# A change to a kernel

A Trainium2 kernel in raw Bass. Each change is traced through the code before it is run; then its result is given, and at the end why.

## The inputs

From the reference program:

~~~python
D_MODEL = 1024
BATCH = 1
SEQ = 128
DEPTH = 1
DEC_BATCH = 1
DEC_SEQ = 512
PAST_LEN = 256
GRID_W = 64
D_MIX = D_MODEL
D_RWKV = D_MIX // 2
D_CONV = D_MIX - D_RWKV
HEAD_DIM = 64
N_RWKV_HEADS = D_RWKV // HEAD_DIM
CONV_WIDTH = 31
LORA_W = 64
LORA_A = 64
LORA_G = 128
N_GROUPS = 4
N_EXP_PER_GROUP = 8
N_EXPERTS = N_GROUPS * N_EXP_PER_GROUP
TOP_K = 2
D_EXPERT = 256
N_MOD = 6
RMS_EPS = 1e-6
LN_EPS = 1e-5
GN_EPS = 64e-5
SHIFT_COLS = 3 * D_RWKV + LORA_W + LORA_A
IN_COLS = SHIFT_COLS + LORA_G + 2 * D_CONV
kernel_name = 'hymba_rwkv7_conformer_hmoe_diffusion_step'
~~~

The reference program's inputs, by name, type and shape:

~~~text
x_prompt: float32 [1, 128, 1024]
x_sample: float32 [1, 512, 1024]
state_rwkv: float32 [1, 1, 2, 8, 64, 64]
c: float32 [1, 1024]
c_ctx: float32 [1024]
ada_w: float32 [1, 1024, 6144]
ada_b: float32 [1, 6144]
norm1_g: float32 [1, 1024]
w_in: float32 [1, 1024, 2816]
tshift_mu: float32 [1, 2, 1664]
decay_w0: float32 [1, 2, 512]
decay_lora_b: float32 [1, 2, 64, 512]
iclr_a0: float32 [1, 2, 512]
iclr_lora_b: float32 [1, 2, 64, 512]
key_k: float32 [1, 2, 512]
key_a: float32 [1, 2, 512]
bonus_r_k: float32 [1, 2, 8, 64]
gate_lora_b: float32 [1, 128, 512]
gn_g: float32 [1, 512]
gn_b: float32 [1, 512]
conv_dw_w: float32 [1, 31, 512]
conv_dw_b: float32 [1, 512]
conv_ln_g: float32 [1, 512]
conv_ln_b: float32 [1, 512]
w_out: float32 [1, 1024, 1024]
norm2_g: float32 [1, 1024]
router_group_w: float32 [1, 1024, 4]
router_group_b: float32 [1, 4]
router_expert_w: float32 [1, 1024, 32]
router_expert_b: float32 [1, 32]
expert_w_gate: float32 [1, 32, 1024, 256]
expert_w_up: float32 [1, 32, 1024, 256]
expert_w_down: float32 [1, 32, 256, 1024]
final_norm_g: float32 [1024]
~~~

## The kernel

This version passes the check below. Parts that the changes do not touch are left out, as marked.

~~~python
from contextlib import ExitStack
import concourse.bass as bass
from concourse import mybir
F32 = mybir.dt.float32
I32 = mybir.dt.int32
U32 = mybir.dt.uint32
ALU = mybir.AluOpType
ACT = mybir.ActivationFunctionType
AX_X = mybir.AxisListType.X
P = 128
D = 1024
KD = D // P
TP, TS = 128, 512
T = TP + TS
TILES = T // P
# ... lines 16 to 22 left out
NEXP, NGRP, EPG, DE = 32, 4, 8, 256
# ... lines 24 to 29 left out
CT = T + 15
# ... lines 31 to 46 left out
class Chain:
    def __init__(self, eng, sem):
        self.eng, self.sem, self.n = eng, sem, 0
    def __call__(self, ins):
        self.n += 1
        ins.then_inc(self.sem, 1)
        self.eng.wait_ge(self.sem, self.n)
    def announce(self, ins, sem, n):
        ins.then_inc(sem, 1)
        self.eng.wait_ge(sem, n)
def build(nc, ins, consts, pos, outs):
    ctx = ExitStack()
    with ctx:
        def sem(name):
            return ctx.enter_context(nc.semaphore(name))
# ... lines 62 to 64 left out
        arena = ctx.enter_context(nc.sbuf_tensor("arena", [P, ARENA], F32))
        psum = [ctx.enter_context(nc.psum_tensor(f"bank{i}", [P, 512], F32)) for i in range(8)]
        def view(off, *shape):
            n = 1
            for s in shape:
                n *= s
            v = arena[:, off:off + n]
            if len(shape) == 2:
                v = v.rearrange("p (a b) -> p a b", b=shape[1])
            if len(shape) == 3:
                v = v.rearrange("p (a b c) -> p a b c", b=shape[1], c=shape[2])
            return v
# ... lines 77 to 79 left out
            def take(self, *shape):
                n = 1
                for s in shape:
                    n *= s
                off = self.at
                self.at += n
                assert self.at <= self.end, (self.at, self.end)
                return view(off, *shape)
# ... lines 88 to 95 left out
        def const(name):
            return cst[:, COFF[name]:COFF[name] + dict(CONSTS)[name]]
        ident, headones, ones = const("ident"), const("headones"), const("ones")
# ... lines 99 to 139 left out
        NADA, NWIN = 3, 5
# ... lines 141 to 150 left out
        regt = Region(wbase, wbase + 2 * D)
        adab, modblk = regt.take(2, 512), regt.take(2, 512)
        condP = view(set1_end, KD, 32)
        regh = Region(set1_at, set1_end)
        hT = regh.take(KD, T)
        wring = regh.take(NWIN, KD, P)
# ... lines 157 to 166 stand in the diff
        d_self, a_self, g_self = sem("vector_step"), sem("scalar_step"), sem("pool_step")
        s_silu, s_gst = sem("cond_silu_done"), sem("gate_sigmoids_stored")
        s_rowsT = sem("rows_transposed")
# ... lines 170 to 192 left out
        def ada_load(m):
            sp = nc.sync
            if m >= NADA:
                sp.wait_ge(s_adamm, m - NADA + 1)
            sp.dma_start(adaw[:, m % NADA], ins["ada_w"][m]).then_inc(s_adaw[m % NADA], 16)
            if m >= 4:
# ... lines 199 to 202 left out
                sp.dma_start(adab[0:2, m % 2],
                             ins["ada_b"][0:1, m * 512:(m + 1) * 512].broadcast_to([2, 512])).then_inc(s_adab[m % 2], 16)
# ... lines 205 to 207 left out
        def sp_front():
            sp = nc.sync
            sp.dma_start(cst, consts).then_inc(s_const, 16)
            sp.dma_start(crow[0:8, :], ins["c_ctx"].rearrange("(k p) -> k p", p=P)).then_inc(s_rows, 16)
            sp.dma_start(crow[8:16, :], ins["c"][0].rearrange("(k p) -> k p", p=P)).then_inc(s_rows, 16)
# ... lines 213 to 239 left out
        def z_taken_by_scalar(chain, n):
# ... lines 241 to 243 left out
            if kind == "ca":
                act.wait_ge(s_zeva, n)
                act.sem_inc(s_zeva, 1)
                return
            act.wait_ge(s_zmm, n + 1)
            if kind == "gate":
                chain(nc.scalar.activation(gbuf[:, 0:HALF], lo[:, 0:HALF], ACT.Sigmoid))
                nc.scalar.activation(gbuf[:, HALF:T], hi[:, 0:HALF], ACT.Sigmoid).then_inc(s_zeva, 1)
# ... lines 252 to 264 left out
            nc.scalar.activation(dst[:, ZS:ZS + HALF - TP], lo[:, TP:HALF], ACT.Copy).then_inc(s_zeva, 1)
        def act_front():
# ... lines 267 to 286 left out
            act.dma_start(lorab[0:64], ins["decay_lora_b"][0].rearrange("o l c -> l o c")).then_inc(s_lora, 16)
            act.dma_start(lorab[64:128], ins["iclr_lora_b"][0].rearrange("o l c -> l o c")).then_inc(s_lora, 16)
            act.wait_ge(s_rows, ROWS_ALL)
            nc.scalar.activation(crow[0:16, :], crow[0:16, :], ACT.Silu).then_inc(s_silu, 1)
# ... lines 291 to 309 left out
            for k in range(4):
                for c, cols in enumerate((slice(0, P), slice(P, T))):
                    ins_ = nc.scalar.activation(hT[:, k, cols], hT[:, k, cols], ACT.Identity,
                                                bias=modcol[:, 0, 2 * k + c:2 * k + c + 1],
                                                scale=modcol[:, 1, 2 * k + c:2 * k + c + 1])
# ... lines 315 to 320 left out
        def mod_block(chain, m):
            dve, i = nc.vector, m - 4
            dve.wait_ge(s_modT, m + 1)
            dve.wait_ge(s_adab[m % 2], 16 * (i // 2 + 1))
# ... lines 325 to 328 left out
        def z_taken_by_vector(chain, n):
# ... lines 330 to 332 left out
            if kind in ("gate", "cb"):
                dve.sem_inc(s_zevd, 1)
# ... lines 335 to 409 left out
        def ada_block(m):
            pe = nc.tensor
            pe.wait_ge(s_adaw[m % NADA], 16 * (m // NADA + 1))
# ... lines 413 to 446 left out
        def pe_front():
# ... lines 448 to 453 left out
            nc.tensor.transpose(psum[3][:, at:at + 16], crow[0:16, :], ident[0:16, 0:16]).then_inc(s_rowsT, 1)
# ... lines 455 to 487 left out
        def current(z, seg):
            d, _, off, n, _ = seg
            return z[:, off:off + n][:, ::-1] if d else z[:, off:off + n]
        def previous(z, seg):
            d, _, off, n, _ = seg
# ... lines 493 to 575 left out
        for _ev, _u, _ in order("pe"):
# ... lines 577 to 604 left out
        def sp_mix():
            sp = nc.sync
            for ev, u, i in order("sp"):
# ... lines 608 to 642 left out
                elif ev == "final":
# ... lines 644 to 646 left out
                    sp.dma_start(gateb, ins["gate_lora_b"][0]).then_inc(s_gateb, 16)
# ... lines 648 to 657 left out
        def act_mix(chain):
            act = nc.scalar
            for ev, u, i in order("act"):
# ... lines 661 to 666 left out
                if ev == "xl":
                    act.wait_ge(s_zeva, ZDONE[12])
                    act.wait_ge(s_zevd, ZDONE[12])
                    for d in range(2):
                        for n, (off, ln, at) in enumerate([(ZP, TP, 0), (ZS, TS, TP)]):
                            seg = (d, 0, off, ln, 0)
                            c = PAR["mu"] + 13 * d + 12
                            chain.announce(nc.scalar.activation(xlora[:, d, at:at + ln], previous(zlora, seg), ACT.Copy,
                                                                scale=par[:, c:c + 1]), s_xlA, 2 * d + n + 1)
# ... lines 676 to 681 left out
                if ev in ("shift_r", "shift_k", "shift_v"):
# ... lines 683 to 687 left out
                    X = (XR, XK, VP[:, C:])[m]
# ... lines 689 to 711 left out
                elif ev == "square":
                    act.wait_ge(s_shiftD, 3 * u + 2)
                    for n, s in enumerate(segs):
                        ins_ = nc.scalar.activation(T0[:, s[4]:s[4] + s[3]], XK[:, s[4]:s[4] + s[3]], ACT.Square,
                                                    scale=pcol("kk", s[0], s[1]))
# ... lines 717 to 778 left out
        def dve_mix(chain):
# ... lines 780 to 784 left out
            for ev, u, i in order("dve"):
# ... lines 786 to 822 left out
                elif ev in ("shift_r", "shift_k", "shift_v"):
                    m = ("shift_r", "shift_k", "shift_v").index(ev)
                    X = (XR, XK, VP[:, C:])[m]
# ... lines 826 to 1011 left out
        def pe_mix():
            pe = nc.tensor
            for ev, u, i in order("pe"):
# ... lines 1015 to 1157 left out
                elif ev == "final":
                    pe.wait_ge(s_ST, step_at(u, 1) + u + 2)
                    for a in range(8):
                        mm = nc.tensor.transpose(psum[6 + a // 4][0:64, (a % 4) * P:(a % 4 + 1) * P],
                                                 ST[:, 0, a, :], ident)
                    mm.then_inc(s_fin, 1)
        EXPERT = 3 * 2048
        NB = 5
# ... lines 1166 to 1178 stand in the diff
        rstd = regs.take(CT)
        g1b, gain2, sh2b = regs.take(2, D), regs.take(2, D), regs.take(2, D)
        h2 = regs.take(D)
        xtmp, xsq, sq_pos = regs.take(D), regs.take(D), regs.take(D)
        rw_, rw_e, rb = regs.take(KD, 4), regs.take(KD, 32), regs.take(36)
        h2T = view(zbase + 3 * PAIRS * ZT + ZT, KD, P)
        routing = Region(ebuf[NB - 1], ebuf[NB - 1] + 4 * CT + 3 * CT)
        h2d = dram("tokens_for_experts", [T, D])
        slots = dram("slots", [NSLOT * P, 4], I32)
        yexp = dram("expert_rows", [2 * T, D])
# ... lines 1189 to 1203 left out
        def sp_out():
# ... lines 1205 to 1212 left out
            sp.dma_start(rw_, ins["router_group_w"][0].rearrange("(k p) n -> p k n", p=P)).then_inc(s_rw, 16)
            sp.dma_start(rw_e, ins["router_expert_w"][0].rearrange("(k p) n -> p k n", p=P)).then_inc(s_rw, 16)
            sp.dma_start(rb[:, 0:4], ins["router_group_b"].broadcast_to([P, 4])).then_inc(s_rw, 16)
            sp.dma_start(rb[:, 4:36], ins["router_expert_b"].broadcast_to([P, 32])).then_inc(s_rw, 16)
            for i in range(TILES):
                sp.dma_start(x2[:, i], tok_src(i)).then_inc(s_x2in, 16)
            for c in range(2):
                for dst, m in ((g1b, 2), (sh2b, 3), (gain2, 4)):
# ... lines 1221 to 1241 stand in the diff
            pe.wait_ge(s_finc, 1)
            for j in range(PAIRS + 1):
                if j < PAIRS:
# ... lines 1245 to 1392 left out
        def act_out(chain):
# ... lines 1394 to 1416 left out
            for j in range(4):
                act.wait_ge(s_cn, j + 1)
                g, b_ = PAR["clg"] + j, PAR["clb"] + j
                chain.announce(nc.scalar.activation(conv[:, j], conv[:, j], ACT.Silu, bias=par[:, b_:b_ + 1],
                                                  scale=par[:, g:g + 1]), s_mixc, j + 1)
            for i in range(TILES):
# ... lines 1423 to 1432 left out
                act.dma_start(h2d[i * P:(i + 1) * P, :], h2).then_inc(s_h2st, 16)
# ... lines 1434 to 1438 left out
        oh = routing.take(2, TILES, 32)
        ohg = routing.take(TILES, 4)
        sel, seq_ = routing.take(TILES, 32), routing.take(TILES, 32)
        both, base = routing.take(TILES, 32), routing.take(TILES + 1, 32)
        pick = routing.take(2, TILES, 32)
        iot = routing.take(32)
        mx, mn = routing.take(2, TILES), routing.take(2, TILES)
# ... lines 1446 to 1452 stand in the diff
        ent = routing.take(NLANE, 4)
        sloti = routing.take(NLANE)
        initt = routing.take(NSLOT, 4)
        MISS = 1 << 20
        NG = 4
# ... lines 1458 to 1474 stand in the diff
            "slot_blank_ready", "slots_blank", "slots_filled", "slots_read", "overflow_list_ready"))
        s_gat = [sem(f"expert_rows_gathered{b}") for b in range(NG)]
        s_escat = [sem(f"expert_out_scattered{b}") for b in range(2)]
        s_fst = [sem(f"final_stored{b}") for b in range(NF)]
        s_et, s_eTa, s_eTd = (sem(n) for n in (
            "expert_rows_turned", "xeT_low_ready", "xeT_high_ready"))
        s_gu, s_silu2, s_hid, s_ht, s_hT, s_edown, s_eoa, s_eod = (sem(n) for n in (
# ... lines 1482 to 1485 left out
        s_ovgo = sem("overflow_dma_may_start")
        s_fg, s_xf, s_fout = sem("final_gains_landed"), sem("final_sum_ready"), sem("final_ready")
        from concourse.bass import IndirectOffsetOnAxis as At
        def dve_route(chain):
            dve = nc.vector
            B5 = [P, TILES, 32]
            iotam = const("expiota")
# ... lines 1493 to 1531 left out
            tot = psum[3][:, 0:160].rearrange("p (i e) -> p i e", e=32)
            for i in range(TILES):
                chain(nc.vector.tensor_tensor(base[:, i + 1], base[:, i], tot[:, i], ALU.add))
# ... lines 1535 to 1564 stand in the diff
            for k in range(2):
                chain(nc.vector.tensor_copy(e2[:, k * TILES:(k + 1) * TILES, 0], tok))
                ins_ = nc.vector.tensor_scalar(e2[:, k * TILES:(k + 1) * TILES, 1], tok, float(k * T), None, ALU.add)
# ... lines 1568 to 1573 stand in the diff
            chain(nc.vector.tensor_tensor(ovc, inc.unsqueeze(1).broadcast_to(so), m_, ALU.is_gt))
            chain(nc.vector.tensor_tensor(ova, ova, ovc, ALU.mult))
# ... lines 1576 to 1584 stand in the diff
            act.wait_ge(s_mx, 1)
            chain.announce(nc.scalar.activation(gexp, gexp, ACT.Exp), s_ge, 1)
            act.wait_ge(s_mx, 2)
# ... lines 1588 to 1592 left out
            nc.tensor.matmul(psum[2][:, 0:160], const("before"), flat, start=True, stop=True)
            nc.tensor.matmul(psum[3][:, 0:160], ones, flat, start=True, stop=True).then_inc(s_rank, 1)
        def pool_route(chain):
            pool = nc.gpsimd
            pool.wait_ge(s_tinit0, 1)
            pool.dma_start(slots.rearrange("(p a) b -> p a b", p=P), initt.bitcast(I32)).then_inc(s_tinit, 16)
# ... lines 1599 to 1603 left out
            for n in range(NLANE):
                pool.indirect_dma_start(out=slots, out_offset=At(ap=sloti[:, n:n + 1].bitcast(U32), axis=0),
                                        in_=ent[:, n, :].bitcast(I32), in_offset=None).then_inc(s_scat, 16)
        def act_table():
            act = nc.scalar
            act.wait_ge(s_scat, 16 * NLANE)
            act.dma_start(tab.bitcast(I32), slots.rearrange("(p a) b -> p a b", p=P)).then_inc(s_tab, 16)
        def gather(pool, n):
# ... lines 1612 to 1759 stand in the diff
                pe.wait_ge(s_gat[n % NG], 16 * (n // NG + 1))
                if n:
                    pe.wait_ge(s_eTa, n)
                    pe.wait_ge(s_eTd, n)
                for c in range(KD):
                    mm = nc.tensor.transpose(psum[c // 4][:, (c % 4) * P:(c % 4 + 1) * P], xe[:, n % NG, c::KD], ident)
                mm.then_inc(s_et, 1)
# ... lines 1767 to 1780 stand in the diff
            def down(n):
                pe.wait_ge(s_hid, n + 1)
                if n:
                    pe.wait_ge(s_hT, n)
                for c in range(2):
                    mm = nc.tensor.transpose(psum[4][:, c * P:(c + 1) * P], hid[:, n % 2, c::2], ident)
                mm.then_inc(s_ht, 1)
                pe.wait_ge(s_hT, n + 1)
# ... lines 1789 to 1809 stand in the diff
            act = nc.scalar
            def turned(n):
                act.wait_ge(s_et, n + 1)
                if n >= 2:
                    act.wait_ge(s_gu, n - 1)
                chain.announce(nc.scalar.activation(xeT[:, n % 2, 0:4], psum[0][:, :].rearrange("p (k t) -> p k t", t=P),
                                                  ACT.Copy), s_eTa, n + 1)
            def out(n):
                act.wait_ge(s_edown, n + 1)
# ... lines 1819 to 1831 stand in the diff
            dve = nc.vector
            def turned(n):
                dve.wait_ge(s_et, n + 1)
                if n >= 2:
                    dve.wait_ge(s_gu, n - 1)
                chain.announce(nc.vector.tensor_copy(xeT[:, n % 2, 4:8], psum[1][:, :].rearrange("p (k t) -> p k t", t=P)),
                             s_eTd, n + 1)
            def out(n):
# ... lines 1840 to 1857 stand in the diff
            return outs["y_prompt"][0] if i == 0 else outs["y_sample"][0, (i - 1) * P:i * P, :]
        def sp_end():
            sp = nc.sync
            for c in range(2):
                sp.dma_start(g2b[:, c], modrows[c:c + 1, 5 * D:6 * D].broadcast_to([P, D])).then_inc(s_fg, 16)
            sp.dma_start(fgain, ins["final_norm_g"].rearrange("(o n) -> o n", o=1).broadcast_to([P, D])
                         ).then_inc(s_fg, 16)
            for i in range(TILES):
                if i >= NF:
                    sp.wait_ge(s_fst[i % NF], 16 * (i // NF))
                for k, dst in enumerate((ya, yb)):
                    sp.dma_start(dst[:, i % NF], yexp[k * T + i * P:k * T + (i + 1) * P, :]).then_inc(s_fin_in[i % NF], 16)
# ... lines 1870 to 1907 left out
        @block.sync
        def _(sp):
# ... lines 1910 to 1920 stand in the diff
            for n in range(4, NEXP):
                experts_load(n)
# ... lines 1923 to 1925 left out
        def _(act):
# ... lines 1927 to 1935 left out
        def _(dve):
# ... lines 1937 to 1944 left out
        def _(pool):
# ... lines 1946 to 1953 left out
        def _(pe):
# ... lines 1955 to 1960 left out
def _constants():
# ... lines 1962 to 1973 left out
    c["ovi"] = np.tile(np.arange(24), (P, 1))
# ... lines 1975 to 2010 left out
~~~

## The check

Each version is built for the chip and then run in the instruction-level simulator with its race detector on. The run must end, and the outputs must be finite and agree with the reference within bounds. A version can fail by a data race, a semaphore race, a deadlock, NaN or inf, wrong values, a read of memory that it has not written, or a refusal by the build. The simulator fills memory that was never written with NaN and refuses most reads of bytes that still belong to an earlier tile. The race detector takes semaphore waits and drains, with what follows from them, as order. Queue order serves between TensorE's matmuls and transposes, except in the row-tile case below; on another engine it does not order a compute instruction's write after an earlier compute instruction's read, whatever the distance. It also counts as data races, when nothing orders them, two engines on one PSUM bank and 32-partition quadrant, reads included; two matmuls from different row tiles of one tiling mode into one bank and quadrant; and two Pool instructions in which different Q7 cores both read or both write the same 16 partitions, the cores being counted from each operand's start partition. A wait on an engine's compute instruction covers its earlier compute instructions. Most reads of SBUF or PSUM bytes last written under another tensor's name are refused, padding included.

## Change 1, to the kernel above

~~~diff
--- before.py
+++ after.py
@@ -157,10 +157,9 @@
         modrows = dram("modrows", [2, 6 * D])
         gsigd = dram("gate_sigmoids", [P, T])
         s_const, s_rows, s_lora = sem("constants_landed"), sem("rows_landed"), sem("lora_landed")
-        s_adaw = s_gtab = [sem(f"ada_block_or_gather_table_landed{b}") for b in range(NADA)]
-        s_adab = s_ptab = [sem(f"ada_bias_or_scatter_table_landed{b}") for b in range(2)]
+        s_adaw = [sem(f"ada_block_landed{b}") for b in range(NADA)]
+        s_adab = [sem(f"ada_bias_landed{b}") for b in range(2)]
         s_win = s_egu = [sem(f"w_in_or_gate_up_landed{b}") for b in range(NWIN)]
-        GTAB_FROM, PTAB_FROM = 4 * 16, 4 * 16
         EGU_FROM = [16 * len(range(b, 22, NWIN)) for b in range(NWIN)]
         s_xt = [sem(f"tokens_landed{b}") for b in range(TILES)]
         s_modst = [sem(f"mod_block_stored{b}") for b in range(2)]
@@ -1166,13 +1165,25 @@
         ebuf = [ARENA - (n + 1) * EXPERT for n in range(NB)]
         regp = Region(wbase, ebuf[NB - 1])
         x2 = regp.take(TILES, D)
-        NPAIR = NEXP // 2
         CAP = P // 2
+        NHOT = 6
+        NPAIR = (NEXP - NHOT) // 2
+        NTILE = NHOT + 1 + NPAIR
+        SECOND = NHOT + NPAIR
+        ROWS = [(0, (0,)), (1, (0,))]
+        for m in range(NPAIR):
+            ROWS.append((NHOT + 1 + m, (NHOT + m, SECOND + m)))
+            if m % 2 and m // 2 < NHOT - 1:
+                ROWS.append((m // 2 + 2, (m // 2 + 1,)))
+        LOADS = []
+        for _tile, _ranks in ROWS:
+            LOADS += [k for k in _ranks if k not in LOADS]
+        LAST_USE = {k: n for n, (_tile, _ranks) in enumerate(ROWS) for k in _ranks}
         NOV = 20
-        NSLOT = NPAIR + NOV
-        OVER = [CAP + P * c for c in range(5)]
+        NSLOT = NTILE + NOV
         tab = regp.take(NSLOT, 4)
         ovid = regp.take(24)
+        eid = regp.take(32)
         regs = Region(ebuf[NB - 1], ebuf[1])
         conv = regs.take(4, CT)
         sq2 = regs.take(2, CT)
@@ -1221,21 +1232,20 @@
                     sp.dma_start(dst[:, c], modrows[c:c + 1, m * D:(m + 1) * D].broadcast_to([P, D])
                                  ).then_inc(s_modb, 16)
             sp.dma_start(h2, ins["norm2_g"].broadcast_to([P, D])).then_inc(s_modb, 16)
-        def expert_of(i):
-            return i // 2 + NPAIR * (i % 2)
         def experts_load(i):
             sp = nc.sync
             b = ebuf[i % NB]
-            done = (i - NB) // 2 + 1
+            e = sp.value_load(eid[0:1, LOADS[i]:LOADS[i] + 1].bitcast(I32), min_val=0, max_val=NEXP - 1)
             for m, name in enumerate(("expert_w_gate", "expert_w_up", "expert_w_down")):
                 if i >= NB:
+                    done = LAST_USE[LOADS[i - NB]] + 1
                     if m == 0:
                         sp.wait_ge(s_gu, done)
                     if m == 2:
                         sp.wait_ge(s_edown, done)
                 landed = s_edw[i % NB] if m == 2 else s_egu[i % NB]
-                sp.dma_start(view(b + 2048 * m, 2048), ins[name][0, expert_of(i)].rearrange("(p c) f -> p (c f)", p=P)
-                             ).then_inc(landed, 16)
+                sp.dma_start(view(b + 2048 * m, 2048), ins[name][0, bass.ds(e, 1)].rearrange(
+                    "o (p c) f -> p (o c f)", p=P)).then_inc(landed, 16)
         def pe_out():
             pe = nc.tensor
             pe.wait_ge(s_YS, step_at(NU - 1, 2))
@@ -1446,7 +1456,10 @@
         gexp = routing.take(TILES, 4)
         t1, t2, t3, t4 = (routing.take(TILES) for _ in range(4))
         r_, ob, kk_, big, tl = (routing.take(2, TILES) for _ in range(5))
+        aa, cap0, dd, isov, row0 = (routing.take(2, TILES) for _ in range(5))
         nt, inc, ovb = routing.take(32), routing.take(32), routing.take(32)
+        key, rank, at_, ce, t32 = (routing.take(32) for _ in range(5))
+        cmp_ = routing.take(32, 32)
         ova, ovc = routing.take(NOV, 32), routing.take(NOV, 32)
         oint = routing.take(24)
         ovn = routing.take(12)
@@ -1458,17 +1471,20 @@
         regm = Region(zbase, wbase)
         xe, xeT = regm.take(NG, D), regm.take(2, KD, P)
         hid, hidT = regm.take(2, 256), regm.take(2, 2, P)
-        eo = regm.take(2, D)
-        gtab, stab, ptab = regm.take(2, 4), regm.take(2, 4), regm.take(2, 4)
-        OVBUF = [ebuf[2], ebuf[3]]
+        eo = regm.take(3, D)
+        rtab = regm.take(4)
+        OVB = NEXP % NB
+        OVSTEP = 8
         rege = Region(zbase, wbase)
         NF = 3
         ya, yb = rege.take(NF, D), rege.take(NF, D)
         g2b, fgain, fsq = rege.take(2, D), rege.take(D), rege.take(D)
         s_edw = [sem(f"expert_down_landed{b}") for b in range(NB)]
-        s_stab = [sem(f"overflow_scale_table_landed{b}") for b in range(2)]
-        OV_LOADS = [len(range(2 + s, NEXP, NB)) for s in range(2)]
-        OV_GATHERS = NPAIR // NG
+        s_rtab = sem("round_table_landed")
+        s_ids = sem("experts_by_rank_ready")
+        OV_LOADS = len(range(OVB, NEXP, NB))
+        OV_GATHERS = len(range(0, NTILE, NG))
+        OV_SCATTERS = len(range(0, NTILE - 2, 2))
         s_mx, s_ge, s_oh, s_rank, s_ent = (sem(n) for n in (
             "gate_logits_centred", "gate_exponentials", "experts_picked", "ranks_summed", "slot_entries_ready"))
         s_tinit0, s_tinit, s_scat, s_tab, s_ovst = (sem(n) for n in (
@@ -1535,30 +1551,45 @@
             chain(nc.vector.tensor_tensor(both, psum[2][:, 0:160].rearrange("p (i e) -> p i e", e=32),
                                           base[:, 0:TILES], ALU.add))
             n_e = base[:, TILES]
-            chain(nc.vector.tensor_scalar(nt, n_e, float(OVER[0]), None, ALU.is_gt))
-            for c in OVER[1:]:
-                chain(nc.vector.scalar_tensor_tensor(nt, n_e, float(c), nt, ALU.is_gt, ALU.add))
+            w3 = [P, 32, 32]
+            chain(nc.vector.scalar_tensor_tensor(key, n_e, 32.0, iotam, ALU.mult, ALU.subtract))
+            chain(nc.vector.tensor_tensor(cmp_, key.unsqueeze(1).broadcast_to(w3), key.unsqueeze(2).broadcast_to(w3),
+                                          ALU.is_gt))
+            chain(nc.vector.tensor_reduce(rank, cmp_, AX_X, ALU.add))
+            chain(nc.vector.tensor_scalar(t32, rank, float(SECOND), float(CAP * NSLOT - NPAIR), ALU.is_ge, ALU.mult))
+            chain(nc.vector.scalar_tensor_tensor(at_, rank, 1.0, rank, ALU.is_ge, ALU.add))
+            chain(nc.vector.tensor_tensor(at_, at_, t32, ALU.add))
+            chain(nc.vector.tensor_scalar(ce, rank, float(NHOT), float(P - CAP), ALU.is_lt, ALU.mult))
+            chain(nc.vector.tensor_scalar(t32, rank, 1.0, float(P), ALU.is_lt, ALU.mult))
+            chain(nc.vector.scalar_tensor_tensor(ce, ce, float(CAP), t32, ALU.add, ALU.add))
+            chain(nc.vector.tensor_tensor(t32, n_e, ce, ALU.subtract))
+            chain(nc.vector.tensor_scalar(nt, t32, 0.0, None, ALU.is_gt))
+            for c in range(1, 5):
+                chain(nc.vector.scalar_tensor_tensor(nt, t32, float(P * c), nt, ALU.is_gt, ALU.add))
             chain(nc.vector.tensor_tensor_scan(inc, const("ones")[:, 0:32], nt, 0.0, ALU.mult, ALU.add))
             chain(nc.vector.tensor_tensor(ovb, inc, nt, ALU.subtract))
             four = [P, 2, TILES, 32]
             chain(nc.vector.tensor_tensor(pick, oh, both.unsqueeze(1).broadcast_to(four), ALU.mult))
             chain(nc.vector.tensor_reduce(r_, pick, AX_X, ALU.add))
-            chain(nc.vector.tensor_tensor(pick, oh, ovb.unsqueeze(1).unsqueeze(1).broadcast_to(four), ALU.mult))
-            chain(nc.vector.tensor_reduce(ob, pick, AX_X, ALU.add))
-            chain(nc.vector.tensor_scalar(kk_, r_, float(OVER[0]), None, ALU.is_ge))
-            for c in OVER[1:]:
-                chain(nc.vector.scalar_tensor_tensor(kk_, r_, float(c), kk_, ALU.is_ge, ALU.add))
-            chain(nc.vector.tensor_scalar(mn, mn, 64.0, None, ALU.add))
-            chain(nc.vector.tensor_scalar(big, mn, float(NPAIR), float(CAP * NSLOT - NPAIR), ALU.is_ge, ALU.mult))
-            chain(nc.vector.tensor_tensor(mn, mn, big, ALU.add))
-            chain(nc.vector.tensor_scalar(big, kk_, 1.0, None, ALU.min))
-            chain(nc.vector.tensor_tensor(tl, ob, kk_, ALU.add))
-            chain(nc.vector.scalar_tensor_tensor(tl, tl, float(NPAIR - 1 + (P - CAP) * NSLOT), mn,
-                                                 ALU.add, ALU.subtract))
-            chain(nc.vector.tensor_tensor(tl, tl, big, ALU.mult))
-            chain(nc.vector.tensor_tensor(tl, tl, mn, ALU.add))
-            chain(nc.vector.scalar_tensor_tensor(tl, r_, float(NSLOT), tl, ALU.mult, ALU.add))
-            chain(nc.vector.scalar_tensor_tensor(tl, kk_, float(-P * NSLOT), tl, ALU.mult, ALU.add))
+            for per_expert, per_row in ((at_, aa), (ovb, ob)):
+                chain(nc.vector.tensor_tensor(pick, oh, per_expert.unsqueeze(1).unsqueeze(1).broadcast_to(four), ALU.mult))
+                chain(nc.vector.tensor_reduce(per_row, pick, AX_X, ALU.add))
+            chain(nc.vector.tensor_scalar(big, aa, float(NHOT + 1), float(P - CAP), ALU.is_lt, ALU.mult))
+            chain(nc.vector.tensor_scalar(cap0, aa, 1.0, float(P), ALU.is_lt, ALU.mult))
+            chain(nc.vector.scalar_tensor_tensor(big, big, float(CAP), cap0, ALU.add, ALU.add))
+            chain(nc.vector.tensor_tensor(dd, r_, big, ALU.subtract))
+            chain(nc.vector.tensor_scalar(isov, dd, 0.0, None, ALU.is_ge))
+            chain(nc.vector.tensor_scalar(kk_, dd, float(P), None, ALU.is_ge))
+            for c in range(2, 5):
+                chain(nc.vector.scalar_tensor_tensor(kk_, dd, float(P * c), kk_, ALU.is_ge, ALU.add))
+            chain(nc.vector.scalar_tensor_tensor(cap0, r_, float(P), cap0, ALU.is_ge, ALU.mult))
+            chain(nc.vector.scalar_tensor_tensor(row0, r_, float(NSLOT), aa, ALU.mult, ALU.add))
+            chain(nc.vector.scalar_tensor_tensor(row0, cap0, (1.0 - P * NSLOT) / P, row0, ALU.mult, ALU.add))
+            chain(nc.vector.scalar_tensor_tensor(tl, dd, float(NSLOT), ob, ALU.mult, ALU.add))
+            chain(nc.vector.scalar_tensor_tensor(tl, kk_, 1.0 - P * NSLOT, tl, ALU.mult, ALU.add))
+            chain(nc.vector.scalar_tensor_tensor(tl, tl, float(NTILE), row0, ALU.add, ALU.subtract))
+            chain(nc.vector.tensor_tensor(tl, tl, isov, ALU.mult))
+            chain(nc.vector.tensor_tensor(tl, tl, row0, ALU.add))
             chain(nc.vector.tensor_copy(sloti.bitcast(I32), tl.rearrange("p a b -> p (a b)")))
             tok = const("lanes")[:, 0:TILES]
             e2 = ent.bitcast(I32)
@@ -1568,6 +1599,11 @@
                 if k == 0:
                     chain(ins_)
             chain.announce(ins_, s_ent, 1)
+            chain(nc.vector.tensor_tensor(cmp_, rank.unsqueeze(1).broadcast_to(w3), iot.unsqueeze(2).broadcast_to(w3),
+                                          ALU.is_equal))
+            chain(nc.vector.tensor_tensor(cmp_, cmp_, iot.unsqueeze(1).broadcast_to(w3), ALU.mult))
+            chain(nc.vector.tensor_reduce(key, cmp_, AX_X, ALU.add))
+            chain.announce(nc.vector.tensor_copy(eid.bitcast(I32), key), s_ids, 1)
             so = [P, NOV, 32]
             m_ = const("ovi")[:, 0:NOV].unsqueeze(2).broadcast_to(so)
             chain(nc.vector.tensor_tensor(ova, ovb.unsqueeze(1).broadcast_to(so), m_, ALU.is_le))
@@ -1576,9 +1612,7 @@
             chain(nc.vector.tensor_tensor(ova, ova, iot.unsqueeze(1).broadcast_to(so), ALU.mult))
             chain(nc.vector.tensor_reduce(oint[:, 0:NOV], ova, AX_X, ALU.add))
             chain(nc.vector.tensor_copy(ovid[:, 0:NOV].bitcast(I32), oint[:, 0:NOV]))
-            chain(nc.vector.tensor_scalar(ovn[:, 0:NOV // 2], const("ovi")[:, 0:NOV:2], inc[:, 31:32], None, ALU.is_lt))
-            chain(nc.vector.tensor_reduce(ovn[:, 10:11], ovn[:, 0:NOV // 2], AX_X, ALU.add))
-            chain(nc.vector.tensor_scalar(ovn[:, 10:11], ovn[:, 10:11], 1.0, None, ALU.max))
+            chain(nc.vector.tensor_scalar(ovn[:, 10:11], inc[:, 31:32], 1.0, None, ALU.max))
             chain.announce(nc.vector.tensor_copy(ovid[:, 23:24].bitcast(I32), ovn[:, 10:11]), s_ovst, 1)
         def act_route(chain):
             act = nc.scalar
@@ -1612,148 +1646,128 @@
             if n >= NG:
                 pool.wait_ge(s_et, n - NG + 1)
             pool.indirect_dma_start(out=xe[:, n % NG], out_offset=None, in_=h2d,
-                                    in_offset=At(ap=tab[:, n, 0:1].bitcast(U32), axis=0),
+                                    in_offset=At(ap=tab[:, ROWS[n][0], 0:1].bitcast(U32), axis=0),
                                     bounds_check=T - 1, oob_is_err=False).then_inc(s_gat[n % NG], 16)
+        def scatter(pool, n):
+            pool.wait_ge(s_eoa, n + 1)
+            pool.wait_ge(s_eod, n + 1)
+            pool.indirect_dma_start(out=yexp, out_offset=At(ap=tab[:, ROWS[n][0], 1:2].bitcast(U32), axis=0),
+                                    in_=eo[:, n % 2], in_offset=None,
+                                    bounds_check=2 * T - 1, oob_is_err=False).then_inc(s_escat[n % 2], 16)
         def pool_experts(chain):
             pool = nc.gpsimd
             pool.wait_ge(s_tab, 16)
             pool.wait_ge(s_h2st, 16 * TILES)
             for n in range(NG - 1):
                 gather(pool, n)
-            for n in range(NPAIR):
-                if n + NG - 1 < NPAIR:
+            for n in range(NTILE - 2):
+                if n + NG - 1 < NTILE:
                     gather(pool, n + NG - 1)
-                if n >= NPAIR - 2:
-                    continue
-                pool.wait_ge(s_eoa, n + 1)
-                pool.wait_ge(s_eod, n + 1)
-                pool.indirect_dma_start(out=yexp, out_offset=At(ap=tab[:, n, 1:2].bitcast(U32), axis=0),
-                                        in_=eo[:, n % 2], in_offset=None,
-                                        bounds_check=2 * T - 1, oob_is_err=False).then_inc(s_escat[n % 2], 16)
+                scatter(pool, n)
         def overflow_rounds(engine):
             engine.wait_ge(s_ovst, 1)
-            return engine.value_load(ovid[0:1, 23:24].bitcast(I32), min_val=1, max_val=NOV // 2)
+            return engine.value_load(ovid[0:1, 23:24].bitcast(I32), min_val=1, max_val=NOV)
         def slot_column(n):
             return slots.rearrange("(p a) b -> p a b", p=P)[:, bass.ds(n, 1), :]
         def sp_overflow():
             sp = nc.sync
             rounds = overflow_rounds(sp)
+            free = LAST_USE[LOADS[NEXP - NB]] + 1
+            assert NTILE - free < OVSTEP
             with sp.Fori(0, rounds) as i:
-                for s in range(2):
-                    sp.wait_ge(s_et, i * 2 + (NPAIR - 1 + s))
-                    sp.dma_start(gtab[:, s:s + 1].bitcast(I32), slot_column(i * 2 + (NPAIR + s))).then_inc(s_gtab[s], 16)
-                for s in range(2):
-                    sp.wait_ge(s_edown, i * 2 + (NPAIR - 1 + s))
-                    e = sp.value_load(ovid[0:1, bass.ds(i * 2 + s, 1)].bitcast(I32), min_val=0, max_val=NEXP - 1)
-                    for j, name in enumerate(("expert_w_gate", "expert_w_up", "expert_w_down")):
-                        sp.dma_start(view(OVBUF[s] + 2048 * j, 2048), ins[name][0, bass.ds(e, 1)].rearrange(
-                            "o (p c) f -> p (o c f)", p=P)).then_inc(s_edw[2 + s] if j == 2 else s_egu[2 + s], 16)
-                    sp.wait_ge(s_escat[s], i * 16 + 8 * (NPAIR - 2))
-                    sp.dma_start(ptab[:, s:s + 1].bitcast(I32), slot_column(i * 2 + (NPAIR - 2 + s))).then_inc(s_ptab[s], 16)
-                    sp.wait_ge(s_eoa, i * 2 + (NPAIR - 1 + s))
-                    sp.wait_ge(s_eod, i * 2 + (NPAIR - 1 + s))
-                    sp.dma_start(stab[:, s:s + 1].bitcast(I32), slot_column(i * 2 + (NPAIR + s))).then_inc(s_stab[s], 16)
-            for s in range(2):
-                sp.wait_ge(s_escat[s], rounds * 16 + 8 * (NPAIR - 2))
-                sp.dma_start(ptab[:, s:s + 1].bitcast(I32), slot_column(rounds * 2 + (NPAIR - 2 + s))).then_inc(s_ptab[s], 16)
-            for s in range(2):
-                sp.wait_ge(s_escat[s], rounds * 16 + 8 * NPAIR)
+                sp.wait_ge(s_edown, i * OVSTEP + free)
+                e = sp.value_load(ovid[0:1, bass.ds(i, 1)].bitcast(I32), min_val=0, max_val=NEXP - 1)
+                for j, name in enumerate(("expert_w_gate", "expert_w_up", "expert_w_down")):
+                    sp.dma_start(view(ebuf[OVB] + 2048 * j, 2048), ins[name][0, bass.ds(e, 1)].rearrange(
+                        "o (p c) f -> p (o c f)", p=P)).then_inc(s_edw[OVB] if j == 2 else s_egu[OVB], 16)
+            sp.wait_ge(s_escat[0], rounds * 16 + 16 * (OV_SCATTERS + 1))
+            sp.wait_ge(s_escat[1], 8 * NTILE)
         def pool_overflow():
             pool = nc.gpsimd
             rounds = overflow_rounds(pool)
             last_token, last_row = pool.to_reg(T - 1), pool.to_reg(2 * T - 1)
-            def scatter(s, i):
-                pool.wait_ge(s_ptab[s], i * 16 + (PTAB_FROM + 16))
-                pool.wait_ge(s_eoa, i * 2 + (NPAIR - 1 + s))
-                pool.wait_ge(s_eod, i * 2 + (NPAIR - 1 + s))
+            with pool.Fori(0, rounds) as i:
+                pool.wait_ge(s_escat[0], i * 16 + 16 * OV_SCATTERS)
+                pool.dma_start(rtab.unsqueeze(1).bitcast(I32), slot_column(i + NTILE)).then_inc(s_rtab, 16)
+                pool.wait_ge(s_rtab, i * 16 + 16)
+                pool.wait_ge(s_et, i * OVSTEP + (NTILE - NG + 1))
                 pool.sem_inc(s_ovgo, 1)
-                pool.indirect_dma_start(out=yexp, out_offset=At(ap=ptab[:, s, 1:2].bitcast(U32), axis=0),
-                                        in_=eo[:, s], in_offset=None,
-                                        bounds_check=last_row, oob_is_err=False).then_inc(s_escat[s], 16)
-            with pool.Fori(0, rounds) as i:
-                for s in range(2):
-                    pool.wait_ge(s_gtab[s], i * 16 + (GTAB_FROM + 16))
-                    pool.wait_ge(s_et, i * 2 + (NPAIR - 1 + s))
-                    pool.sem_inc(s_ovgo, 1)
-                    pool.indirect_dma_start(out=xe[:, s], out_offset=None, in_=h2d,
-                                            in_offset=At(ap=gtab[:, s, 0:1].bitcast(U32), axis=0),
-                                            bounds_check=last_token, oob_is_err=False).then_inc(s_gat[s], 16)
-                for s in range(2):
-                    scatter(s, i)
-            for s in range(2):
-                scatter(s, rounds)
+                pool.indirect_dma_start(out=xe[:, 0], out_offset=None, in_=h2d,
+                                        in_offset=At(ap=rtab[:, 0:1].bitcast(U32), axis=0),
+                                        bounds_check=last_token, oob_is_err=False).then_inc(s_gat[0], 16)
+                pool.wait_ge(s_eoa, i + (NTILE + 1))
+                pool.wait_ge(s_eod, i + (NTILE + 1))
+                pool.sem_inc(s_ovgo, 1)
+                pool.indirect_dma_start(out=yexp, out_offset=At(ap=rtab[:, 1:2].bitcast(U32), axis=0),
+                                        in_=eo[:, 2], in_offset=None,
+                                        bounds_check=last_row, oob_is_err=False).then_inc(s_escat[0], 16)
+            scatter(pool, NTILE - 2)
+            scatter(pool, NTILE - 1)
         def pe_overflow():
             pe = nc.tensor
             with pe.Fori(0, overflow_rounds(pe)) as i:
-                for s in range(2):
-                    pe.wait_ge(s_gat[s], i * 16 + 16 * (OV_GATHERS + 1))
-                    pe.wait_ge(s_eTa, i * 2 + (NPAIR + s))
-                    pe.wait_ge(s_eTd, i * 2 + (NPAIR + s))
-                    for c in range(KD):
-                        mm = nc.tensor.transpose(psum[c // 4][:, (c % 4) * P:(c % 4 + 1) * P], xe[:, s, c::KD], ident)
-                    mm.then_inc(s_et, 1)
-                    pe.wait_ge(s_eTa, i * 2 + (NPAIR + s + 1))
-                    pe.wait_ge(s_eTd, i * 2 + (NPAIR + s + 1))
-                    pe.wait_ge(s_egu[2 + s], i * 32 + (EGU_FROM[2 + s] + 32 * OV_LOADS[s] + 32))
-                    pe.wait_ge(s_hid, i * 2 + (NPAIR + s - 1))
-                    gu, _ = wview(OVBUF[s])
-                    for c in range(KD):
-                        mm = nc.tensor.matmul(psum[2 + s][:, :], xeT[:, s, c], gu[:, :, c, :],
-                                              start=(c == 0), stop=(c == KD - 1))
-                    mm.then_inc(s_gu, 1)
-                for s in range(2):
-                    pe.wait_ge(s_hid, i * 2 + (NPAIR + s + 1))
-                    pe.wait_ge(s_hT, i * 2 + (NPAIR + s))
+                pe.wait_ge(s_gat[0], i * 16 + 16 * (OV_GATHERS + 1))
+                pe.wait_ge(s_eTa, i + NTILE)
+                pe.wait_ge(s_eTd, i + NTILE)
+                for c in range(KD):
+                    mm = nc.tensor.transpose(psum[c // 4][:, (c % 4) * P:(c % 4 + 1) * P], xe[:, 0, c::KD], ident)
+                mm.then_inc(s_et, OVSTEP)
+                pe.wait_ge(s_eTa, i + (NTILE + 1))
+                pe.wait_ge(s_eTd, i + (NTILE + 1))
+                pe.wait_ge(s_egu[OVB], i * 32 + (EGU_FROM[OVB] + 32 * OV_LOADS + 32))
+                pe.wait_ge(s_hid, i + NTILE)
+                gu, wd = wview(ebuf[OVB])
+                for c in range(KD):
+                    mm = nc.tensor.matmul(psum[2][:, :], xeT[:, 0, c], gu[:, :, c, :], start=(c == 0), stop=(c == KD - 1))
+                mm.then_inc(s_gu, 1)
+                pe.wait_ge(s_hid, i + (NTILE + 1))
+                pe.wait_ge(s_hT, i + NTILE)
+                for c in range(2):
+                    mm = nc.tensor.transpose(psum[4][:, c * P:(c + 1) * P], hid[:, 0, c::2], ident)
+                mm.then_inc(s_ht, 1)
+                pe.wait_ge(s_hT, i + (NTILE + 1))
+                pe.wait_ge(s_eoa, i + NTILE)
+                pe.wait_ge(s_eod, i + NTILE)
+                pe.wait_ge(s_edw[OVB], i * 16 + (16 * OV_LOADS + 16))
+                for h in range(2):
                     for c in range(2):
-                        mm = nc.tensor.transpose(psum[4][:, c * P:(c + 1) * P], hid[:, s, c::2], ident)
-                    mm.then_inc(s_ht, 1)
-                    pe.wait_ge(s_hT, i * 2 + (NPAIR + s + 1))
-                    pe.wait_ge(s_eoa, i * 2 + (NPAIR + s))
-                    pe.wait_ge(s_eod, i * 2 + (NPAIR + s))
-                    pe.wait_ge(s_edw[2 + s], i * 16 + (16 * OV_LOADS[s] + 16))
-                    _, wd = wview(OVBUF[s])
-                    for h in range(2):
-                        for c in range(2):
-                            mm = nc.tensor.matmul(psum[5 + h][:, :], hidT[:, s, c], wd[:, c, h * 512:(h + 1) * 512],
-                                                  start=(c == 0), stop=(c == 1))
-                    mm.then_inc(s_edown, 1)
+                        mm = nc.tensor.matmul(psum[5 + h][:, :], hidT[:, 0, c], wd[:, c, h * 512:(h + 1) * 512],
+                                              start=(c == 0), stop=(c == 1))
+                mm.then_inc(s_edown, OVSTEP)
         def act_overflow():
             act = nc.scalar
             with act.Fori(0, overflow_rounds(act)) as i:
-                for s in range(2):
-                    act.wait_ge(s_et, i * 2 + (NPAIR + s + 1))
-                    act.wait_ge(s_gu, i * 2 + (NPAIR + s - 1))
-                    nc.scalar.activation(xeT[:, s, 0:4], psum[0][:, :].rearrange("p (k t) -> p k t", t=P),
-                                         ACT.Copy).then_inc(s_eTa, 1)
-                    act.wait_ge(s_gu, i * 2 + (NPAIR + s + 1))
-                    nc.scalar.activation(hid[:, s], psum[2 + s][:, 0:256], ACT.Silu).then_inc(s_silu2, 1)
-                for s in range(2):
-                    act.wait_ge(s_edown, i * 2 + (NPAIR + s + 1))
-                    act.wait_ge(s_stab[s], i * 16 + 16)
-                    act.wait_ge(s_escat[s], i * 16 + 8 * NPAIR)
-                    nc.scalar.activation(eo[:, s, 0:512], psum[5][:, :], ACT.Copy, scale=stab[:, s, 2:3]).then_inc(s_eoa, 1)
+                act.wait_ge(s_et, i * OVSTEP + (NTILE + OVSTEP))
+                act.wait_ge(s_gu, i + NTILE)
+                nc.scalar.activation(xeT[:, 0, 0:4], psum[0][:, :].rearrange("p (k t) -> p k t", t=P),
+                                     ACT.Copy).then_inc(s_eTa, 1)
+                act.wait_ge(s_gu, i + (NTILE + 1))
+                nc.scalar.activation(hid[:, 0], psum[2][:, 0:256], ACT.Silu).then_inc(s_silu2, 1)
+                act.wait_ge(s_edown, i * OVSTEP + (NTILE + OVSTEP))
+                act.wait_ge(s_rtab, i * 16 + 16)
+                act.wait_ge(s_escat[0], i * 16 + 16 * OV_SCATTERS)
+                nc.scalar.activation(eo[:, 2, 0:512], psum[5][:, :], ACT.Copy, scale=rtab[:, 2:3]).then_inc(s_eoa, 1)
         def dve_overflow():
             dve = nc.vector
             with dve.Fori(0, overflow_rounds(dve)) as i:
-                for s in range(2):
-                    dve.wait_ge(s_et, i * 2 + (NPAIR + s + 1))
-                    dve.wait_ge(s_gu, i * 2 + (NPAIR + s - 1))
-                    nc.vector.tensor_copy(xeT[:, s, 4:8], psum[1][:, :].rearrange("p (k t) -> p k t", t=P)
-                                          ).then_inc(s_eTd, 1)
-                    dve.wait_ge(s_silu2, i * 2 + (NPAIR + s + 1))
-                    nc.vector.tensor_tensor(hid[:, s], hid[:, s], psum[2 + s][:, 256:512], ALU.mult).then_inc(s_hid, 1)
-                for s in range(2):
-                    dve.wait_ge(s_ht, i * 2 + (NPAIR + s + 1))
-                    nc.vector.tensor_copy(hidT[:, s], psum[4][:, 0:256].rearrange("p (k t) -> p k t", t=P)
-                                          ).then_inc(s_hT, 1)
-                    dve.wait_ge(s_edown, i * 2 + (NPAIR + s + 1))
-                    dve.wait_ge(s_stab[s], i * 16 + 16)
-                    dve.wait_ge(s_escat[s], i * 16 + 8 * NPAIR)
-                    nc.vector.tensor_scalar(eo[:, s, 512:1024], psum[6][:, :], stab[:, s, 2:3], None, ALU.mult
-                                            ).then_inc(s_eod, 1)
+                dve.wait_ge(s_et, i * OVSTEP + (NTILE + OVSTEP))
+                dve.wait_ge(s_gu, i + NTILE)
+                nc.vector.tensor_copy(xeT[:, 0, 4:8], psum[1][:, :].rearrange("p (k t) -> p k t", t=P)).then_inc(s_eTd, 1)
+                dve.wait_ge(s_silu2, i + (NTILE + 1))
+                nc.vector.tensor_tensor(hid[:, 0], hid[:, 0], psum[2][:, 256:512], ALU.mult).then_inc(s_hid, 1)
+                dve.wait_ge(s_ht, i + (NTILE + 1))
+                nc.vector.tensor_copy(hidT[:, 0], psum[4][:, 0:256].rearrange("p (k t) -> p k t", t=P)).then_inc(s_hT, 1)
+                dve.wait_ge(s_edown, i * OVSTEP + (NTILE + OVSTEP))
+                dve.wait_ge(s_rtab, i * 16 + 16)
+                dve.wait_ge(s_escat[0], i * 16 + 16 * OV_SCATTERS)
+                nc.vector.tensor_scalar(eo[:, 2, 512:1024], psum[6][:, :], rtab[:, 2:3], None, ALU.mult).then_inc(s_eod, 1)
         def wview(b):
             gu = view(b, 4096).rearrange("p (m c f) -> p m c f", m=2, c=KD)
             return gu, view(b + 4096, 2, D)
+        def column_tiles(n):
+            ranks = ROWS[n][1]
+            w = P // len(ranks)
+            return [(slice(w * j, w * j + w), ebuf[LOADS.index(k) % NB]) for j, k in enumerate(ranks)]
         def pe_experts():
             pe = nc.tensor
             def turn(n):
@@ -1767,14 +1781,14 @@
             def gate_up(n):
                 pe.wait_ge(s_eTa, n + 1)
                 pe.wait_ge(s_eTd, n + 1)
-                for i in (2 * n, 2 * n + 1):
+                for k in ROWS[n][1]:
+                    i = LOADS.index(k)
                     pe.wait_ge(s_egu[i % NB], EGU_FROM[i % NB] + 32 * (i // NB + 1))
                 if n >= 2:
                     pe.wait_ge(s_hid, n - 1)
                 for c in range(KD):
-                    for e in range(2):
-                        r = slice(CAP * e, CAP * e + CAP)
-                        gu, _ = wview(ebuf[(2 * n + e) % NB])
+                    for r, b in column_tiles(n):
+                        gu, _ = wview(b)
                         mm = nc.tensor.matmul(psum[2 + n % 2][r, :], xeT[:, n % 2, c, r], gu[:, :, c, :],
                                               start=(c == 0), stop=(c == KD - 1))
                 mm.then_inc(s_gu, 1)
@@ -1789,21 +1803,21 @@
                 if n:
                     pe.wait_ge(s_eoa, n)
                     pe.wait_ge(s_eod, n)
-                for i in (2 * n, 2 * n + 1):
+                for k in ROWS[n][1]:
+                    i = LOADS.index(k)
                     pe.wait_ge(s_edw[i % NB], 16 * (i // NB + 1))
                 for h in range(2):
                     for c in range(2):
-                        for e in range(2):
-                            r = slice(CAP * e, CAP * e + CAP)
-                            _, wd = wview(ebuf[(2 * n + e) % NB])
+                        for r, b in column_tiles(n):
+                            _, wd = wview(b)
                             mm = nc.tensor.matmul(psum[5 + h][r, :], hidT[:, n % 2, c, r], wd[:, c, h * 512:(h + 1) * 512],
                                                   start=(c == 0), stop=(c == 1))
                 mm.then_inc(s_edown, 1)
             pe.wait_ge(s_ent, 1)
             turn(0)
-            for n in range(NPAIR):
+            for n in range(NTILE):
                 gate_up(n)
-                if n + 1 < NPAIR:
+                if n + 1 < NTILE:
                     turn(n + 1)
                 down(n)
         def act_experts(chain):
@@ -1819,13 +1833,13 @@
                 if n >= 2:
                     act.wait_ge(s_escat[n % 2], 16 * (n // 2))
                 chain.announce(nc.scalar.activation(eo[:, n % 2, 0:512], psum[5][:, :], ACT.Copy,
-                                                  scale=tab[:, n, 2:3]), s_eoa, n + 1)
+                                                  scale=tab[:, ROWS[n][0], 2:3]), s_eoa, n + 1)
             act.wait_ge(s_tab, 16)
             turned(0)
-            for n in range(NPAIR):
+            for n in range(NTILE):
                 act.wait_ge(s_gu, n + 1)
                 chain.announce(nc.scalar.activation(hid[:, n % 2], psum[2 + n % 2][:, 0:256], ACT.Silu), s_silu2, n + 1)
-                if n + 1 < NPAIR:
+                if n + 1 < NTILE:
                     turned(n + 1)
                 out(n)
         def dve_experts(chain):
@@ -1840,18 +1854,18 @@
                 dve.wait_ge(s_edown, n + 1)
                 if n >= 2:
                     dve.wait_ge(s_escat[n % 2], 16 * (n // 2))
-                chain.announce(nc.vector.tensor_scalar(eo[:, n % 2, 512:1024], psum[6][:, :], tab[:, n, 2:3], None,
+                chain.announce(nc.vector.tensor_scalar(eo[:, n % 2, 512:1024], psum[6][:, :], tab[:, ROWS[n][0], 2:3], None,
                                                      ALU.mult), s_eod, n + 1)
             dve.wait_ge(s_tab, 16)
             turned(0)
-            for n in range(NPAIR):
+            for n in range(NTILE):
                 dve.wait_ge(s_silu2, n + 1)
                 chain.announce(nc.vector.tensor_tensor(hid[:, n % 2], hid[:, n % 2], psum[2 + n % 2][:, 256:512],
                                                      ALU.mult), s_hid, n + 1)
                 dve.wait_ge(s_ht, n + 1)
                 chain.announce(nc.vector.tensor_copy(hidT[:, n % 2], psum[4][:, 0:256].rearrange("p (k t) -> p k t", t=P)),
                              s_hT, n + 1)
-                if n + 1 < NPAIR:
+                if n + 1 < NTILE:
                     turned(n + 1)
                 out(n)
         def tok_dst(i):
@@ -1910,11 +1924,9 @@
             sp_front()
             sp_mix()
             sp_out()
-            for n in range(2):
-                experts_load(n)
-            sp.wait_ge(s_mx, 1)
+            sp.wait_ge(s_ids, 1)
             sp.wait_ge(s_h2st, 16 * TILES)
-            for n in range(2, 4):
+            for n in range(4):
                 experts_load(n)
             sp.wait_ge(s_ovst, 1)
             sp.wait_ge(s_tab, 16)
~~~

### Trace

1. The diff, hunk by hunk.
 - Semaphores: `s_adaw`/`s_adab` lose the aliases `s_gtab`/`s_ptab`.
 - Plan: `NHOT=6`, `NPAIR=13`, `NTILE=20`, `SECOND=19`, `NSLOT=40`; `ROWS`, `LOADS`, `LAST_USE`, `eid`.
 - `experts_load`: the expert id comes from a register, and the slot-free count from `LAST_USE`.
 - Routing scratch: five [2,5] tiles, five [32] tiles, `cmp_` [32,32].
 - `regm`: `eo` goes to 3 buffers, with one `rtab`; overflow uses `ebuf[OVB]`.
 - `dve_route`: ranking, capacities, slot rows, `eid`, round count.
 - Pool, SP, PE, Act and DVE overflow: one tile per round, `s_et`/`s_edown` stepping by 8.
 - Main loops run over 20 tiles with `column_tiles`; SP start waits on `s_ids`.

2. Plan. `ROWS` begins (0,(0)), (1,(0)), (7,(6,19)), (8,(7,20)), (2,(1)), (9,(8,21)) and ends (17,(16,29)), (18,(17,30)), (19,(18,31)). That is 2+13+5 = 20 entries, each column 0..19 once. `LOADS` = 0,6,19,7,20,1,8,21,9,22,2,...,5,16,29,17,30,18,31: 32 entries, all distinct.

3. Are ranks a permutation? `key = 32*n_e - iotam`. The removed `mn + 64` suggests that `iotam` is e-64; its definition is left out. Keys 32n-e+64 are distinct for e in 0..31. `cmp_[a,b] = key[b] > key[a]`, reduced over b, gives the rank of a. All values stay far below 2^24, so fp32 is exact.

4. Slot positions. `at_` = rank + (rank>=1): 0→0, 1→2, 5→6, 6→7, 18→19. For rank >= 19 it adds 64*40-13: rank 19 gives column 7, lane +64; rank 31 gives column 19, lane +64. These match `ROWS`. The capacity `ce` is 256 at rank 0, 128 at ranks 1..5, otherwise 64. Per row, `aa < 7` picks the hot ones and `aa < 1` rank 0, giving the same numbers.

5. Rank 0 with r=130: `row0` = 5200+0, then 128*(1-5120)/128 = -5119, giving 81 = lane 2, column 1. Overflow: rank 8, r=70, dd=6: tl = 240+ob, +20 = lane 6, column 20+ob. With dd=130, kk=1: 5200+ob-5119+20 = 101+ob = lane 2, column 21+ob. `nt` counts >0,128,...,512, enough for 640-64. `(1-5120)/128` is exact in binary.

6. Overflow tile count. With 1280 assignments, an expert outside the hot six overflows only above 64; 19 experts at 65 put 13 past capacity. That is below `NOV`=20, so column i+20 stays below 40.

7. `eid`: `cmp_[r,e] = (rank[e]==r)*e`, summed, copied to int, announced on `s_ids`. SP waits `s_ids` before its first `value_load`, so the bytes are written. The removed `s_mx` wait is on the same DVE chain, earlier than `s_ids`, so `s_ids` covers it. Loads 2 and 3 still follow `s_h2st`; load 4, over the routing scratch, still follows `s_ovst` and `s_tab`.

8. Routing space in floats, limit 7*655 = 4585: 180+320+20+320+352+320+32+20+20+20+50+50+96+160+1024+1280+24+12+50+160 = 4510, taking `NLANE`=10. That is 18040 bytes against 18340. It fits.

9. `regm`: 4096+2048+512+512+3072+4 = 10244 floats = 40976 bytes. `rege` in the same region needs 6144+2048+1024+1024 = 10240 = 40960 bytes and passes. Sixteen bytes more are needed than the proven size. `zbase` and `wbase` are left out, so the total cannot be settled; this remains open. `regp` grows by 48 floats, its end also left out.

10. Ring of weights. Load 5 (rank 1, slot 0) waits for 0's last use, tile 1: `s_gu>=2`, `s_edown>=2`. Tile 1 needs only load 0, so there is no cycle. Middle: load 15 (rank 3) waits on `LOADS[10]`=2, tile 7, done 8; rank 3 is first used at tile 10. Last: load 31 (rank 31) waits on `LOADS[26]`=16, tile 17, done 18; used at tile 19. Could the hot expert be overwritten between tiles 0 and 1? `LAST_USE[0]`=1 closes it.

11. Matmuls. A hot tile takes 128 columns, a pair takes 64 at output partitions 0 and 64. The two pair groups lie in different quadrants, and PSUM clears `has_written` per bank and quadrant, so their interleaved starts are independent. K is 128, so no second row tile arises.

12. Pool, normal part. Gathers 0,1,2, then n+3 up to 19; scatters 0..17. `s_escat[0]` gets nine scatters = 144, `OV_SCATTERS`=9. Act `out(18)` waits `s_escat[0]>=144`, `out(19)` waits `s_escat[1]>=144` (tiles 1..17 odd, nine). Both are met before scatters 18 and 19, which come after the loop.

13. Overflow round 0. Pool waits `s_escat[0]>=144`, loads `rtab`, waits 16, then `s_et>=17`, which is tile 16, the last user of `xe[:,0]`. PE waits `s_gat[0]>=96` (gathers 0,4,8,12,16, then this). PE increments `s_et` 20→28; Act and DVE wait 28. `s_gu>=20` frees `xeT[:,0]`; `s_hid>=20` frees `psum[2]`; `s_eoa`/`s_eod>=20` free `psum[5]`/`psum[6]`.

14. Round 1. Pool waits `s_escat[0]>=160`. Could scatter 18 supply it? It is issued after the loop, so only round 0's scatter can. `s_et>=25` is met by 28 only, since tiles reach 20. `rtab` is rewritten after that scatter, whose `s_eoa`/`s_eod>=21` waits cover both scale reads and, through PE, the gather.

15. SP overflow. `OVB`=2; loads 2,7,...,27 give `OV_LOADS`=6. `LOADS[27]`=29, last used in tile 17, so `free`=18. Round 0 waits 18. Round 1 waits 26, above 20, met by 28. PE waits `s_egu[2]` at 32*7 beyond its base and `s_edw[2]` at 112. All agree, and the previous round's increments are complete before the next loads.

16. `hid[:,0]` and `hidT[:,0]`: Act has waited `s_edown` of the previous round, so PE's transposes of `hid` are over; DVE has waited the same before writing `hidT`. `eo[:,2]` is rewritten after `s_escat[0]>=144+16i`. These close. The end waits are rounds*16+160 on `[0]` and 160 on `[1]`, exactly ten odd scatters; `rege` loads come after.

17. Does an increment of 8 from a matmul stand? The Trainium skill's overview says that compute semaphores increment by 1, DMA ones by 16. It names no refusal of a larger add, and the builder's handling is not printed. Open risk. Thirty-two unrolled `value_load`s on SP also use registers whose number is not given.

18. Blank lanes: gathers with out-of-range rows leave `xe` as it was. `initt`'s fill is left out. With no overflow, the `max(...,1)` round uses a blank column and `ovid[0]`=0, a valid expert. `rtab.unsqueeze(1)` is [P,1,4], the shape of `slot_column`.

19. Weighing. No data or count fault was found. The riskiest new access is the reload of `ebuf[2]` and reuse of `eo[:,2]` in rounds; `sp.wait_ge(s_edown, i * OVSTEP + free)` and `s_escat[0]` at `i * 16 + 16 * OV_SCATTERS` close them. What remains open is build-side: 16 bytes in `regm`, 48 floats in `regp`, the add of 8, registers. The forecast is a pass.

Verdict before the run: it passes the check (chance of passing: 77 in 100).

### Result

The version passed the check.

## Why change 1 passed

A near version failed with a data race:

~~~text
RaceCondition: Single-core race (core 0)
WRITE(arena) without proper synchronization with prior op WRITE(arena) that updates expert_rows_gathered3 to 80, but this WRITE only waited on expert_rows_gathered3 >= 64. Both are SDMA packets (numbered per (queue, engine) ring, over the whole run, in the order their producers registered them): prior is packets on SWDGE queue 0 (qPoolDynamic) engines 0,1,2,3,4,5,6,7,8,9,10,11,12,13,14,15 (#54 on engine 0); current is packets on SWDGE queue 0 (qPoolDynamic) engines 0,1,2,3,4,5,6,7,8,9,10,11,12,13,14,15 (#57 on engine 0): same ring (engine 0), but no packet from #54 up to (not including) #57 ca [cut]
[cut]
~~~

From that version to this one:

~~~diff
--- before.py
+++ after.py
@@ -1665,5 +1665,4 @@
                     gather(pool, n + NG - 1)
                 scatter(pool, n)
-            gather(pool, NTILE - 1)
         def overflow_rounds(engine):
             engine.wait_ge(s_ovst, 1)
~~~

The change removes the `if n >= NPAIR - 2: continue` loop. Pool now scatters in `for n in range(NTILE - 2)` while gathers run ahead under `if n + NG - 1 < NTILE`. The shortened loop could easily have left gathers uncounted. With `NTILE` 20 and `NG` 4, trips 0 to 16 issue gathers 3 to 19 and trip 17 issues none. Every tile is therefore gathered once, and slot 3 gets 3, 7, 11, 15 and 19, ending `s_gat[3]` at 80.

The near version adds `gather(pool, NTILE - 1)` after that loop. It writes `xe[:, 3]` again, and its own guard is `pool.wait_ge(s_et, n - NG + 1)`, which is 16; the waits of `scatter(pool, 17)` before it, `s_eoa` and `s_eod` at 18, do not reach tile 19's gather either. That value means PE turned tile 15, whose gather brought `expert_rows_gathered3` to 64. The message names this: the prior write raises the semaphore to 80, the current one waited only for 64, and both are on the same Pool queue. The Trainium skill's DMA page says that DMAs on one queue are not ordered without the completion semaphore.

The other reuse holds too. Round i waits `s_et` at 8i+17 before refilling `xe[:, 0]` and `s_escat[0]` at 16i+144 before reloading `rtab`. Only the previous round's +8 and its scatter can meet these values when i is at least 1, because scatter 18 is issued after the rounds.

The trace in hindsight. The forecast was right. Step 12 decides the point of the near failure: "Gathers 0,1,2, then n+3 up to 19" is one gather per tile. It did not ask what a repeated one would do. Steps 13 to 16 close the rounds, and their values 17, 144, 96, 160, 25, 26 and 112 recount.
Step 3 guessed the form of `iotam`, step 8 assumed `NLANE` is 10, and steps 7, 9 and 18 rested on left-out lines. The pass settles that `regm` fits, that the build and simulator accept an increment of 8 from a matmul, and that the unrolled `value_load` calls find registers. It does not settle the increment of 8 on a chip: not run.

To carry over. When a prefetching loop's bounds are changed, list each gather index once, prologue and tail included: a second gather into the same slot is a write after write that queue order does not cover, and the reader's count protects only against the slot's earlier tile.
